# A change to a kernel

A Trainium2 kernel in raw Bass. Each change is traced through the code before it is run; then its result is given, and at the end why.

## The inputs

From the reference program:

~~~python
D_MODEL = 1024
BATCH = 1
SEQ = 256
DEPTH = 2
DEC_BATCH = 8
DEC_SEQ = 8
PAST_LEN = 2048
PAGE_SIZE = 128
BRANCH_W = D_MODEL // 2
H_A = 4
DH_A = BRANCH_W // H_A
H_B = 4
DH_B = BRANCH_W // H_B
H_C = 4
DH_C = BRANCH_W // H_C
W_D = BRANCH_W
CONV_W = 3
N_BRANCH = 4
D_FF = 4 * D_MODEL
CHUNK = 64
ROPE_BASE = 10000.0
LN_EPS = 1e-5
NEG_BIG = -1e30
GATE_CLAMP = 1.0 - 1e-6
ALPHA = (2 * DEPTH) ** 0.25
BETA = (8 * DEPTH) ** -0.25
SPLIT_SIZES = (BRANCH_W,) * 4 + (H_A, H_A) + (BRANCH_W,) * 4 + (BRANCH_W,) * 4 + (BRANCH_W,) * 3
P_IN = 15 * BRANCH_W + 2 * H_A
kernel_name = 'hybrid_mlstm_ret_hgrn2_conv_step'
_drawn_inputs = setup_inputs
def setup_inputs(seed: int = 0) -> dict:
    key = jax.random.key(seed)
    ks = jax.random.split(key, 32)
    f32 = jnp.float32
    nrm = lambda k, s: jax.random.normal(k, s, f32)
    return {
        'x_prompt': nrm(ks[0], (BATCH, SEQ, D_MODEL)),
        'x_sample': nrm(ks[1], (DEC_BATCH, DEC_SEQ, D_MODEL)),
        'state_mlstm_C': 0.5 * nrm(ks[2], (DEPTH, DEC_BATCH, H_A, DH_A, DH_A)),
        'state_mlstm_n': 0.5 * nrm(ks[3], (DEPTH, DEC_BATCH, H_A, DH_A)),
        'state_mlstm_m': 2.0 + nrm(ks[4], (DEPTH, DEC_BATCH, H_A)),
        'state_ret': nrm(ks[5], (DEPTH, DEC_BATCH, H_B, DH_B, DH_B)),
        'state_hgrn': 0.5 * nrm(ks[6], (DEPTH, DEC_BATCH, H_C, DH_C, DH_C)),
        'state_conv': nrm(ks[7], (DEPTH, DEC_BATCH, CONV_W - 1, W_D)),
        'w_in': nrm(ks[8], (DEPTH, D_MODEL, P_IN)) * D_MODEL ** -0.5,
        'b_mlstm_gate': jnp.concatenate([0.1 * nrm(ks[9], (DEPTH, H_A)),
                                         jnp.linspace(3.0, 6.0, H_A, dtype=f32)[None, :] + 0.1 * nrm(ks[10], (DEPTH, H_A))], axis=-1),
        'norm_a': 1.0 + 0.05 * nrm(ks[11], (DEPTH, BRANCH_W)),
        'norm_b': 1.0 + 0.05 * nrm(ks[12], (DEPTH, BRANCH_W)),
        'norm_c': 1.0 + 0.05 * nrm(ks[13], (DEPTH, BRANCH_W)),
        'lb_c': 0.5 * nrm(ks[14], (DEPTH, H_C * DH_C)),
        'conv_w': nrm(ks[15], (DEPTH, CONV_W, W_D)) * CONV_W ** -0.5,
        'w_branch': nrm(ks[16], (DEPTH, N_BRANCH, BRANCH_W, D_MODEL)) * (BRANCH_W ** -0.5 * BETA),
        'w_gate': nrm(ks[17], (DEPTH, D_MODEL, N_BRANCH * D_MODEL)) * D_MODEL ** -0.5,
        'b_gate': 0.1 * nrm(ks[18], (DEPTH, N_BRANCH * D_MODEL)),
        'w_out': nrm(ks[19], (DEPTH, D_MODEL, D_MODEL)) * (D_MODEL ** -0.5 * BETA),
        'ln1_g': 1.0 + 0.05 * nrm(ks[20], (DEPTH, D_MODEL)),
        'ln1_b': 0.02 * nrm(ks[21], (DEPTH, D_MODEL)),
        'ln2_g': 1.0 + 0.05 * nrm(ks[22], (DEPTH, D_MODEL)),
        'ln2_b': 0.02 * nrm(ks[23], (DEPTH, D_MODEL)),
        'w_up': nrm(ks[24], (DEPTH, D_MODEL, D_FF)) * D_MODEL ** -0.5,
        'w_down': nrm(ks[25], (DEPTH, D_FF, D_MODEL)) * (D_FF ** -0.5 * BETA),
    }
def setup_inputs(seed=0):
    import zlib
    import numpy as np
    out = dict(_drawn_inputs(seed))
    spreads = {}
    factors = {'norm_a': 8.0, 'norm_b': 8.0, 'norm_c': 8.0, 'b_gate': 7.052}
    for name, (base, spread) in spreads.items():
        noise = np.random.default_rng([zlib.crc32(name.encode()), seed]).standard_normal(out[name].shape)
        drawn = base * np.exp(spread * noise) if base else spread * noise
        out[name] = __import__('jax').numpy.asarray(drawn.astype(out[name].dtype))
    for name, factor in factors.items():
        out[name] = (out[name] * factor).astype(out[name].dtype)
    return out
~~~

## The kernel

This version passes the check below. Parts that the changes do not touch are left out, as marked.

~~~python
from contextlib import ExitStack
import concourse.bass as bass
from concourse import mybir
ALU = mybir.AluOpType
ACT = mybir.ActivationFunctionType
F32 = mybir.dt.float32
F32R = mybir.dt.float32r
BF16 = mybir.dt.bfloat16
U32 = mybir.dt.uint32
P = 128
DEPTH, SEQ, NB, DS = 2, 256, 8, 8
NS = NB * DS
T = SEQ + NS
H = 4
DM = 1024
KD = DM // P
KF = 4 * KD
ALPHA = (2 * DEPTH) ** 0.25
KSCALE = float(P) ** -0.5
EPS = 1e-5
CLAMP = 1.0 - 1e-6
NEG = -1e30
SP4 = 448
TILES = ((0, P), (P, P), (SEQ, NS))
RING = 3
BANKS = 3
LEVELS = (4, 8, 16, 32, 64)
PN, PCW, PBG, PLN, PLB = 0, 12, 24, 56, 88
NPAR = 92
def const_layout():
    at, off = {}, 0
    for name, n in (("ident", P), ("perm", P), ("tri", P), ("trib", P), ("diag", P), ("lv4", P), ("lv8", P),
                    ("lv16", P), ("lv32", P), ("lv64", P), ("dtab", H * 320), ("inter", H * NS),
                    ("toend", H * 2), ("seqmask", NB), ("vmask", H * NB), ("cos", T), ("sin", T),
                    ("scan", T), ("sel", H * P)):
        at[name] = (off, n)
        off += n
    return at, off
CONST_AT, NCONST = const_layout()
def slots_of_layer():
    s = []
    for kind in ("vC", "fC", "qC", "gC", "vA", "qA", "kA", "oA", "ifA", "cD", "xD", "bD"):
        s += [("in", kind, h) for h in range(1 if kind == "ifA" else H)]
    def mixed(n):
        for half in range(2):
            for m in range(4):
                s.append(("gate", n, 4 * half + m))
            for m in range(2):
                s.append(("br", n, 4 * half + 2 * m))
    mixed("C")
    for kind in ("vB", "qB", "kB", "gB"):
# ... lines 52 to 59 left out
SLOTS = slots_of_layer()
NSLOT = len(SLOTS)
IN_COL = {"ifA": 2048, "qA": 0, "kA": 512, "vA": 1024, "oA": 1536, "qB": 2056, "kB": 2568, "vB": 3080, "gB": 3592,
          "qC": 4104, "fC": 4616, "vC": 5128, "gC": 5640, "xD": 6152, "bD": 6664, "cD": 7176}
BRANCH = {"A": 0, "B": 1, "C": 2, "D": 3}
Y_PAIR = {"C": 0, "A": 1, "B": 0, "D": 1}
MIXERS = "CAB"
def tiles_of_layer():
    t = []
    for i, (kind, a, b) in enumerate(SLOTS):
        if kind == "br":
            t += [("br", a, b), ("br", a, b + 1)]
        elif kind != "down" or b == 3:
            t.append((kind, a, b))
        if turns_values(i):
            t.append(("vt", *SLOTS[i - 1][1:]))
    return t
def turns_values(i):
    return i > 0 and SLOTS[i - 1][0] == "in" and SLOTS[i - 1][1][0] == "v"
def sigmoids(tile):
    return tile[0] == "gate" or tile[0] == "in" and tile[1] in ("fC", "qC", "gC", "oA", "gB")
def frees(tile):
    kind, a, _ = tile
    if kind in ("gate", "vt"):
        return "act"
    return "dve" if kind != "in" or a in ("fC", "qC", "gC", "gB", "xD") else "act"
def hi_engine(c):
    return "dve" if c >= RING and sigmoids(SLOTS[(c - RING) % NSLOT]) else "act"
LTILES = tiles_of_layer()
NTILE = len(LTILES)
def freed(engine, n):
    full, rest = divmod(n, NTILE)
    per = sum(frees(t) == engine for t in LTILES)
    return full * per + sum(frees(t) == engine for t in LTILES[:rest])
def rounded(engine, n):
    return sum(hi_engine(c) == engine for c in range(n))
BEFORE = "before"
PHASES = {
# ... lines 98 to 105 left out
    "b_rope": (("pe", ("fin", -1, 1)), ("dve", 0)),
    "b_score": (("pe", ("b_rope", 0, 1)), ("dve", 0)),
    "numC": (("pe", ("fin", -1, 1)), ("act", (0, ("fin", -1, 3))), ("dve", 0)),
    "numA": (("pe", (("a_score", 0, 3), ("fin", -1, 2))), ("act", 0), ("dve", 0), ("dve", 1), ("act", 3)),
    "numB": (("pe", (("b_score", 0, 1), ("fin", -1, 2))), ("act", (0, ("fin", -1, 3))), ("dve", 0)),
    "b_mean": (("pe", ("num", 0, 1)), ("dve", 0), ("act", 1)),
    "finC": (("pe", (("num", 0, 1), ("num", 0, 2))), ("dve", 0), ("act", (0, ("fin", -1, 3))), ("dve", 2)),
    "finA": (("pe", ("num", 0, 4)), ("dve", 0), ("act", (0, ("fin", -1, 3))), ("dve", 2)),
    "finB": (("pe", (("b_mean", 0, 2), ("num", 0, 2))), ("dve", 0), ("act", (0, ("fin", -1, 3))), ("dve", 2)),
    "conv": (("dve", BEFORE),),
    "d_split": (("dve", BEFORE),),
}
COST = {"c_log": 1, "c_first": 1, "c_level": 2, "c_last": 3, "a_gate": 1, "a_cum": 1, "a_row": 2,
        "a_score": 2, "b_rope": 2, "b_score": 1, "numC": 1, "numA": 3, "numB": 1, "b_mean": 1,
        "finC": 2, "finA": 1, "finB": 1}
def phases(stage, n):
    return PHASES[stage if stage in PHASES else stage + n]
def schedule_of_layer():
    index = {s: i for i, s in enumerate(SLOTS)}
    last = lambda kind: index[("in", kind, H - 1)]
    chain = [("c_log", "C", h, last("fC") + 1) for h in range(2)]
# ... lines 127 to 129 left out
        chain += [("num", "C", h, 0), ("fin", "C", h, 0)]
    chain += [("a_gate", "A", 0, index[("in", "ifA", 0)] + 1), ("a_cum", "A", 0, 0), ("a_row", "A", 0, 0)]
    for h in range(H):
        chain += [("a_score", "A", h, 0), ("num", "A", h, 0), ("fin", "A", h, 0)]
    for h in range(H):
        chain += [("b_rope", "B", h, last("gB") + 1), ("b_score", "B", h, 0), ("num", "B", h, 0),
                  ("b_mean", "B", h, 0), ("fin", "B", h, last("gB") + 1)]
    before = {index[("gate", "C", 0)]: "C", index[("br", "A", 0)]: "A", index[("br", "B", 0)]: "B"}
# ... lines 138 to 154 left out
SCHEDULE = schedule_of_layer()
def phase_counts():
    done = {"pe": 0, "act": 0, "dve": 0}
# ... lines 158 to 163 left out
        _, stage, n, h = item
# ... lines 165 to 187 left out
PHASE_TABLE, PHASES_PER_LAYER = phase_counts()
def stages_behind(i):
    found, at = [], None
    for item, rows in zip(SCHEDULE, PHASE_TABLE):
        if item[0] == "slot":
            at = item[1]
        elif at == i:
            found.append((*item[1:], rows))
    return found
def mixer_end(n):
    return max(rows[-1][2] for item, rows in zip(SCHEDULE, PHASE_TABLE)
               if item[0] == "mix" and item[2] == n and item[1] in ("fin", "d_split"))
def tiles_in(i):
    kind, _, b = SLOTS[i]
    return 2 if kind == "br" else int(kind != "down" or b == 3) + turns_values(i)
def slot_of_tile():
    return [i for i in range(NSLOT) for _ in range(tiles_in(i))]
TILE_SLOT = slot_of_tile()
def ends_norm(i):
    return {("out", KD - 1, 0): 0, ("down", KD - 1, 3): 1}.get(SLOTS[i])
def norm_input(i):
    kind, a, b = SLOTS[i]
    if kind == "out":
        return a, 0
    return (a, 1) if kind == "down" and b == 3 else (None, None)
def paired(i):
    return i == 1 or SLOTS[i] == ("up", 1, 0)
HALF = KD // 2
SHIFT_DVE = 3
HEADS_PER_LAYER = 3 * H
def trunk(nc, w, x, cst, par, ifb, st, n0, m0, cb, y_out, sp_out, ss_out, n_out, m_out, c_out):
    with ExitStack() as ctx:
        def sb(name, shape, dt=F32, where=ctx):
            return where.enter_context(nc.sbuf_tensor(name, shape, dt))
        def sem(name):
            return ctx.enter_context(nc.semaphore(name))
        xh = sb("xh", [P, KD, T], F32R)
        xl = sb("xl", [P, KD, T], F32R)
# ... lines 226 to 241 left out
        mix = sb("mix", [P, KD, T])
# ... lines 243 to 250 left out
        hh = sb("hh", [P, T])
        sq = sb("sq", [P, T])
# ... lines 253 to 277 left out
        gps = [ctx.enter_context(nc.psum_tensor(f"gps{i}", [P, 512], F32)) for i in range(BANKS)]
        xp = [ctx.enter_context(nc.psum_tensor(f"xp{i}", [P, 512], F32)) for i in range(5)]
        def c_(name, rows=P):
            off, n = CONST_AT[name]
            return con[0:rows, off:off + n]
# ... lines 283 to 288 left out
        tile_free = {"act": sem("tile_free_act"), "dve": sem("tile_free_dve")}
# ... lines 290 to 296 left out
        ln_half, ln_center, ln_sq, ln_sqsum = sem("ln_half"), sem("ln_center"), sem("ln_sq"), sem("ln_sqsum")
# ... lines 298 to 303 left out
        def q_of(n, h):
            return (za if n == "A" else zc)[:, 0, h, :]
        def k_of(n, h):
            return (za if n == "A" else zc)[:, 1, h, :]
        def v_of(n, h, tile):
            rows = TILES[tile][1]
            return (va if n == "A" else vc)[0:rows, h, tile, :]
        def state_of(n, h):
            return H * MIXERS.index(n) + h if n in MIXERS else None
        def blocks(ap, lo, hi, m):
            return ap[:, :, lo:hi].rearrange("p h (b two m) -> p h b two m", two=2, m=m)
        def per_seq(ap):
            return ap.rearrange("p (b t) -> p b t", t=DS)
        def sample_u(h):
            return ud[:, h, SEQ + 2:SEQ + 2 + NB * (DS + 2)].rearrange("p (b t) -> p b t", t=DS + 2)
        def follow(eng, layer, waits):
            for e, count in waits:
                count = layer * PHASES_PER_LAYER[e] + max(count, 0)
                if count:
                    eng.wait_ge(mix_done[e], count)
        def settled(eng, layer, tile, i):
            n = layer * NTILE + tile - tiles_in(i)
            for e in ("act", "dve"):
                if freed(e, n):
                    eng.wait_ge(tile_free[e], freed(e, n))
        @block.sync
        def _(sp):
            sp.dma_start(raw[:, 0, :, :], w[0, 0]).then_inc(raw_in[0], 16)
            for i in range(KD // 2):
                sp.dma_start(mix[:, 2 * i:2 * i + 2, :], x[:, 2 * i:2 * i + 2, :]).then_inc(x_in[i], 16)
            for c in range(1, RING):
                sp.dma_start(raw[:, c, :, :], w[0, c]).then_inc(raw_in[c], 16)
# ... lines 336 to 369 left out
            for m in range(KD):
                sp.wait_ge(y_ready, m + 1)
                sp.dma_start(y_out[:, m, :], mix[:, m, :]).then_inc(y_sent, 16)
            sp.wait_ge(y_sent, 16 * KD)
            sp.wait_ge(s_out, 32 * DEPTH * HEADS_PER_LAYER)
# ... lines 375 to 381 left out
            def shift(q):
                pool.wait_ge(ln_shift, 2 * q + 1)
                for m in range(SHIFT_DVE, KD):
                    pool.wait_ge(ln_sq, KD * q + m + 1)
                    nc.gpsimd.tensor_tensor(mix[:, m, :], mix[:, m, :], sq[:, :], ALU.subtract).then_inc(ln_shifted, 1)
# ... lines 387 to 394 left out
        def _(act):
            nc.scalar.preload_act_table_set("natural_log_exp_and_others")
            chain = [0]
            def link(ins):
                chain[0] += 1
                ins.then_inc(act_chain, 1)
                act.wait_ge(act_chain, chain[0])
            def split_hi(c):
                if c >= DEPTH * NSLOT or hi_engine(c) != "act":
                    return
                act.wait_ge(raw_in[c % RING], 16 * (c // RING + 1))
                if c >= RING:
                    act.wait_ge(slot_done, c - RING + 1)
                nc.scalar.activation(whi[:, c % RING, :, :], raw[:, c % RING, :, :],
                                     ACT.Copy).then_inc(hi_done["act"], 1)
            def evict(layer, i):
                g = layer * NTILE + i
                kind, a, b = LTILES[i]
                bank = gps[g % BANKS]
                ps = bank[:, 0:T]
                t = tt[:, g % BANKS, :]
                if kind in ("br", "out", "down") or a == "xD":
                    return
                act.wait_ge(slot_done, layer * NSLOT + TILE_SLOT[i] + 1)
                free = tile_free["act"]
                if kind == "vt":
                    v = va if a == "vA" else vc
                    nc.scalar.activation(v[:, b, 0:2, :], bank[:, 0:2 * P].rearrange("p (a c) -> p a c", a=2), ACT.Copy)
                    nc.scalar.activation(v[0:NS, b, 2, :], bank[0:NS, 2 * P:3 * P], ACT.Copy).then_inc(free, 1)
                elif kind == "up":
                    nc.scalar.activation(t, ps, ACT.Relu).then_inc(act_part, 1)
                elif sigmoids(LTILES[i]):
                    if kind == "gate":
                        j = KD * BRANCH[a] + b
                        link(nc.scalar.activation(t, ps, ACT.Abs, bias=prm[:, layer, PBG + j:PBG + j + 1]))
                    else:
                        link(nc.scalar.activation(t, ps, ACT.Abs))
                    link(nc.scalar.activation(t, t, ACT.Exp, scale=-1.0))
                    nc.scalar.activation(t, t, ACT.Ln, bias=1.0).then_inc(act_part, 1)
                elif a[0] == "v":
                    nc.scalar.activation(vf[:, b % 2, :], ps, ACT.Copy).then_inc(free, 1)
                elif a == "ifA":
                    nc.scalar.activation(iff_fm[:, :], bank[0:2 * H, 0:T], ACT.Identity,
                                         bias=bif[:, layer:layer + 1]).then_inc(free, 1)
                elif a in ("qA", "kA", "qB", "kB"):
                    dst = (q_of if a[0] == "q" else k_of)(a[1], b)
                    nc.scalar.activation(dst, ps, ACT.Copy, scale=KSCALE if a[0] == "k" else 1.0).then_inc(free, 1)
                else:
                    nc.scalar.activation(bd[:, b, :], ps, ACT.Copy).then_inc(free, 1)
            def evict_second(layer, i):
                if not sigmoids(LTILES[i]):
                    return
                g = layer * NTILE + i
                kind, a, b = LTILES[i]
                t = tt[:, g % BANKS, :]
                seconds[0] += 1
                act.wait_ge(dve_part, seconds[0])
                if kind == "gate":
                    nc.scalar.activation(gt[:, b % 4, :], t, ACT.Exp).then_inc(tile_free["act"], 1)
                elif a == "oA":
                    nc.scalar.activation(za[:, 2, b, :], t, ACT.Exp).then_inc(tile_free["act"], 1)
                else:
                    nc.scalar.activation(t, t, ACT.Exp, scale=-1.0 if a == "fC" else 1.0).then_inc(act_part, 1)
            def phase(stage, n, h, k, layer, done):
# ... lines 459 to 490 left out
                    else:
                        nc.scalar.activation(sq[:, :], xp[3][:, 0:T], ACT.Square)
                        done(nc.scalar.activation(hh[:, :], xp[3][:, 0:T], ACT.Copy))
                elif stage == "num":
                    done(nc.scalar.activation(sq[:, :], hh[:, :], ACT.Square))
                elif stage == "b_mean":
                    done(nc.scalar.activation(sq[:, :], hh[:, :], ACT.Square))
                elif stage == "fin":
                    link(nc.scalar.activation(rs[:, :], xp[4][:, 0:T], ACT.Ln, scale=1.0 / P, bias=eps[:, 0:1]))
                    done(nc.scalar.activation(rs[:, :], rs[:, :], ACT.Exp, scale=-0.5))
            def squares(layer, which, m):
                for j in {HALF: range(3), HALF + 1: range(3, HALF + 2)}.get(m, range(m, m + 1) if m > HALF else ()):
                    e = KD * (2 * layer + which) + j
                    act.wait_ge(ln_center, e + 1)
                    if j >= BANKS:
                        act.wait_ge(ln_added, (KD - 2) * (2 * layer + which) + max(j - BANKS, 1))
                    nc.scalar.activation(tt[:, j % BANKS, :], mix[:, j, :], ACT.Square).then_inc(ln_sq, 1)
            def layer_norm(layer, which):
                q = 2 * layer + which
                act.wait_ge(ln_mean, q + 1)
                nc.scalar.activation(sq[:, :], xp[1][:, 0:T], ACT.Copy, scale=1.0 / KD).then_inc(ln_shift, 1)
                nc.scalar.activation(hh[:, :], xp[1][:, 0:T], ACT.Square, scale=1.0 / KD).then_inc(ln_shift, 1)
                act.wait_ge(ln_var, q + 1)
                link(nc.scalar.activation(rs[:, :], rs[:, :], ACT.Ln, bias=eps[:, 0:1]))
                nc.scalar.activation(rs[:, :], rs[:, :], ACT.Exp, scale=-0.5).then_inc(ln_rstd, 1)
                for m in range(KD):
                    act.wait_ge(ln_scaled, KD * q + m + 1)
                    bias = prm[:, layer, PLN + 16 * which + 8 + m:PLN + 16 * which + 9 + m]
                    if q == 2 * DEPTH - 1:
                        nc.scalar.activation(mix[:, m, :], mix[:, m, :], ACT.Identity, bias=bias).then_inc(y_ready, 1)
                    else:
                        nc.scalar.activation(xh[:, m, :], mix[:, m, :], ACT.Identity, bias=bias).then_inc(x_hi, 1)
            split_hi(0)
            for k in range(KD):
                act.wait_ge(x_in[k // 2], 16)
                nc.scalar.activation(xh[:, k, :], mix[:, k, :], ACT.Copy).then_inc(x_hi, 1)
            split_hi(1)
            split_hi(2)
            seconds = [0]
            for layer in range(DEPTH):
                tile = 0
                for item, rows in zip(SCHEDULE, PHASE_TABLE):
                    if item[0] == "slot":
                        slot_i = item[1]
                        for i in range(tile - tiles_in(slot_i - 1) if slot_i else 0, tile):
                            evict_second(layer, i)
                        split_hi(layer * NSLOT + slot_i + RING)
                        for _ in range(tiles_in(item[1])):
                            evict(layer, tile)
                            tile += 1
                        if layer == 0 and slot_i == H - 1:
                            act.wait_ge(setup_lb, 1)
                            nc.scalar.activation(oml[:, 1, :], oml[:, 0, :], ACT.Exp).then_inc(setup_act, 1)
                            act.wait_ge(setup_dve, 1)
# ... lines 545 to 558 left out
        def _(dve):
            V = nc.vector
            chain = [0]
            def link(ins):
                chain[0] += 1
                ins.then_inc(dve_chain, 1)
                dve.wait_ge(dve_chain, chain[0])
            for k in range(KD):
                dve.wait_ge(x_hi, k + 1)
                V.tensor_tensor(xl[:, k, :], mix[:, k, :], xh[:, k, :].bitcast(F32), ALU.subtract).then_inc(x_lo, 1)
            dve.wait_ge(ident_in, 16)
            dve.wait_ge(const_in, 48)
            V.tensor_copy(negb[:, :], ee[:, :])
            V.tensor_copy(idb[:, :], ident)
            V.memset(eps[:, :], EPS)
            V.tensor_tensor(oml[:, 0, :], prm[:, 1, PLB:PLB + H], prm[:, 0, PLB:PLB + H], ALU.subtract).then_inc(setup_lb, 1)
            dve.wait_ge(setup_act, 1)
            link(V.tensor_scalar_add(oml[:, 1, :], oml[:, 1, :], 1.0))
# ... lines 577 to 580 left out
            def split_hi(c):
                if c >= DEPTH * NSLOT or hi_engine(c) != "dve":
                    return
                dve.wait_ge(raw_in[c % RING], 16 * (c // RING + 1))
                dve.wait_ge(slot_done, c - RING + 1) if c >= RING else None
                V.tensor_copy(whi[:, c % RING, :, :], raw[:, c % RING, :, :]).then_inc(hi_done["dve"], 1)
            def evict_second(layer, i):
                kind, a, b = LTILES[i]
                if not sigmoids(LTILES[i]) or kind == "gate" or a == "oA":
                    return
                g = layer * NTILE + i
                t = tt[:, g % BANKS, :]
                act_parts[0] += 1
                dve.wait_ge(act_part, act_parts[0])
                if a == "fC":
                    V.tensor_scalar(zc[:, 1, b, :], t, oml[:, layer, b:b + 1], None, ALU.mult).then_inc(tile_free["dve"], 1)
                else:
                    V.tensor_tensor(zc[:, 0 if a == "qC" else 3, b, :], gps[g % BANKS][:, 0:T], t,
                                    ALU.mult).then_inc(tile_free["dve"], 1)
            def evict(layer, i):
                g = layer * NTILE + i
                kind, a, b = LTILES[i]
                if frees(LTILES[i]) != "dve" and not sigmoids(LTILES[i]):
                    return
                ps = gps[g % BANKS][:, 0:T]
                t = tt[:, g % BANKS, :]
                free = tile_free["dve"]
                if kind in ("br", "out", "down") or a == "xD":
                    dve.wait_ge(slot_done, layer * NSLOT + TILE_SLOT[i] + 1)
                else:
                    act_parts[0] += 1
                    dve.wait_ge(act_part, act_parts[0])
                if kind == "up":
                    link(V.tensor_tensor(t, t, t, ALU.mult))
                    link(V.tensor_copy(ah[:, a, :], t))
                    V.tensor_tensor(al[:, a, :], t, ah[:, a, :].bitcast(F32), ALU.subtract).then_inc(free, 1)
                elif kind in ("out", "down"):
                    link(V.scalar_tensor_tensor(out=mix[:, a, :], in0=xh[:, a, :].bitcast(F32), scalar=ALPHA, in1=ps,
                                                op0=ALU.mult, op1=ALU.add))
                    V.scalar_tensor_tensor(out=mix[:, a, :], in0=xl[:, a, :].bitcast(F32), scalar=ALPHA,
                                           in1=mix[:, a, :], op0=ALU.mult, op1=ALU.add).then_inc(free, 1)
                elif kind == "gate":
                    j = KD * BRANCH[a] + b
                    link(V.tensor_scalar(gt[:, b % 4, :], ps, prm[:, layer, PBG + j:PBG + j + 1], 0.0, ALU.add, ALU.min))
                    V.tensor_tensor(t, gt[:, b % 4, :], t, ALU.subtract).then_inc(dve_part, 1)
                elif kind == "br":
                    if a == "C":
                        V.tensor_tensor(mix[:, b, :], ps, gt[:, b % 4, :], ALU.mult).then_inc(free, 1)
                    else:
                        link(V.tensor_tensor(t, ps, gt[:, b % 4, :], ALU.mult))
                        V.tensor_tensor(mix[:, b, :], mix[:, b, :], t, ALU.add).then_inc(free, 1)
                elif a == "xD":
                    V.memset(ud[:, b, 0:2], 0.0)
                    V.tensor_tensor(ud[:, b, 2:2 + SEQ], ps[:, 0:SEQ], bd[:, b, 0:SEQ], ALU.mult)
                    V.tensor_copy(sample_u(b)[:, :, 0:2], cbs[:, layer, b, :, :])
                    V.tensor_tensor(sample_u(b)[:, :, 2:2 + DS], per_seq(ps[:, SEQ:T]), per_seq(bd[:, b, SEQ:T]),
                                    ALU.mult).then_inc(free, 1)
                elif a == "fC":
                    V.scalar_tensor_tensor(out=t, in0=ps, scalar=0.0, in1=t, op0=ALU.max, op1=ALU.add).then_inc(dve_part, 1)
                else:
                    V.scalar_tensor_tensor(out=t, in0=ps, scalar=0.0, in1=t, op0=ALU.min,
                                           op1=ALU.subtract).then_inc(dve_part, 1)
            def split_mix(m):
                V.tensor_copy(ah[:, m, :], mix[:, m, :]).then_inc(mix_split, 1)
                splits[0] += 1
                dve.wait_ge(mix_split, splits[0])
                V.tensor_tensor(al[:, m, :], mix[:, m, :], ah[:, m, :].bitcast(F32), ALU.subtract).then_inc(mix_split, 1)
                splits[0] += 1
            def spans(m):
                return [(0, SEQ)] + ([(SEQ, T)] if m == DS // 2 else [])
            def distances(m, buf):
                for lo, hi in spans(m):
                    b = blocks(zc[:, 2, :, :], lo, hi, m)
                    z = blocks(z12[:, buf, :, :], lo, hi, m)
                    mid = b[:, :, :, 0, m - 1:m].to_broadcast([P, H, (hi - lo) // (2 * m), m])
                    V.tensor_tensor(z[:, :, :, 0, :], mid, b[:, :, :, 0, :], ALU.subtract)
                    last = V.tensor_tensor(z[:, :, :, 1, :], b[:, :, :, 1, :], mid, ALU.subtract)
                return last
            def apply_qk(m, buf):
                for lo, hi in spans(m):
                    z = blocks(z12[:, buf, :, :], lo, hi, m)
                    q = blocks(zc[:, 0, :, :], lo, hi, m)
                    k = blocks(zc[:, 1, :, :], lo, hi, m)
                    V.tensor_tensor(z[:, :, :, 0, :], z[:, :, :, 0, :], k[:, :, :, 0, :], ALU.mult)
                    last = V.tensor_tensor(z[:, :, :, 1, :], z[:, :, :, 1, :], q[:, :, :, 1, :], ALU.mult)
                return last
# ... lines 667 to 669 left out
                def late(ap, width):
                    if not level:
                        return ap
                    return ap.rearrange("p (b two m) -> p b two m", two=2, m=m)[:, :, 1, :]
# ... lines 674 to 687 left out
            def phase(stage, n, h, k, layer, done):
# ... lines 689 to 763 left out
                    V.tensor_tensor(pt[:, h, 0:256], xp[1][:, 0:256], d[:, 0:256], ALU.mult)
                    V.tensor_tensor(pt[:, h, 256:384], xp[1][:, 256:384], d[:, 0:128], ALU.mult)
                    done(V.tensor_tensor(pt[0:NS, h, 384:SP4], xp[1][0:NS, 384:SP4], d[0:NS, 256:320], ALU.mult))
                elif stage == "num" and k == 3:
                    link(V.tensor_tensor(sq[:, :], sq[:, :], xp[2][:, 0:T], ALU.max))
                    link(V.reciprocal(sq[:, :], sq[:, :]))
                    done(V.tensor_tensor(hh[:, :], xp[3][:, 0:T], sq[:, :], ALU.mult))
                elif stage == "num":
                    if n == "A":
                        ends, mask = (ee[:, 255:256], ee[:, 383:384]), ee[0:NS, 384 + DS - 1:SP4:DS]
                    elif n == "B":
# ... lines 775 to 826 left out
            def split_y(n, h, y):
                pair = Y_PAIR[n]
                link(V.tensor_copy(yh[:, pair, h, :], y))
                return V.tensor_tensor(yl[:, pair, h, :], y, yh[:, pair, h, :].bitcast(F32), ALU.subtract)
            def add_block(layer, which, m):
                total = hh if m < HALF else sq
                first = m in (1, HALF + 1)
                ins = V.tensor_tensor(total[:, :], mix[:, m - 1, :] if first else total[:, :], mix[:, m, :], ALU.add)
                if m in (HALF - 1, KD - 2):
                    ins.then_inc(ln_sum, 1)
                else:
                    link(ins)
            def add_squares(layer, which, blocks_):
                q = 2 * layer + which
                for j in blocks_:
                    dve.wait_ge(ln_sq, KD * q + j + 1)
                    if j > 1:
                        dve.wait_ge(ln_added, (KD - 2) * q + j - 1)
                    V.tensor_tensor(rs[:, :], tt[:, 0, :] if j == 1 else rs[:, :], tt[:, j % BANKS, :],
                                    ALU.add).then_inc(ln_added, 1)
            def center(layer, which, m):
                q = 2 * layer + which
                if m == HALF:
                    dve.wait_ge(ln_half, q + 1)
                for j in range(HALF + 1) if m == HALF else (m,):
                    V.scalar_tensor_tensor(out=mix[:, j, :], in0=xp[0][:, 0:T], scalar=-1.0 / HALF, in1=mix[:, j, :],
                                           op0=ALU.mult, op1=ALU.add).then_inc(ln_center, 1)
                if m == HALF + 1:
                    dve.wait_ge(ln_center, KD * q + m + 1)
                    add_block(layer, which, m)
                    add_squares(layer, which, (1, 2))
                elif m == HALF + 2:
                    dve.wait_ge(ln_center, KD * q + m + 1)
                    add_block(layer, which, m)
                    add_squares(layer, which, (3, 4, 5))
                elif m == HALF + 3:
                    add_squares(layer, which, (6,))
            def layer_norm(layer, which):
                q = 2 * layer + which
                dve.wait_ge(ln_shift, 2 * (q + 1))
                dve.wait_ge(ln_sqsum, q + 1)
                V.scalar_tensor_tensor(out=rs[:, :], in0=xp[2][:, 0:T], scalar=1.0 / DM, in1=hh[:, :],
                                       op0=ALU.mult, op1=ALU.subtract).then_inc(ln_var, 1)
                for m in range(SHIFT_DVE):
                    last = V.tensor_tensor(mix[:, m, :], mix[:, m, :], sq[:, :], ALU.subtract)
                link(last)
                dve.wait_ge(ln_rstd, q + 1)
                last = q == 2 * DEPTH - 1
                for m in range(KD):
                    if m >= SHIFT_DVE:
                        dve.wait_ge(ln_shifted, (KD - SHIFT_DVE) * q + m - SHIFT_DVE + 1)
                    gain = prm[:, layer, PLN + 16 * which + m:PLN + 16 * which + m + 1]
                    V.scalar_tensor_tensor(out=mix[:, m, :], in0=mix[:, m, :], scalar=gain, in1=rs[:, :],
                                           op0=ALU.mult, op1=ALU.mult).then_inc(ln_scaled, 1)
                    if m and not last:
                        low_part(layer, which, q, m - 1)
                if not last:
                    low_part(layer, which, q, KD - 1)
            def low_part(layer, which, q, m):
                bias = prm[:, layer, PLN + 16 * which + 8 + m:PLN + 16 * which + 9 + m]
                dve.wait_ge(x_hi, KD * (q + 1) + m + 1)
                V.scalar_tensor_tensor(out=xl[:, m, :], in0=mix[:, m, :], scalar=bias, in1=xh[:, m, :].bitcast(F32),
                                       op0=ALU.add, op1=ALU.subtract).then_inc(x_lo, 1)
            act_parts, splits = [0], [0]
            dve.wait_ge(setup_pool, 1)
            for layer in range(DEPTH):
                tile = 0
                for item, rows in zip(SCHEDULE, PHASE_TABLE):
                    if item[0] == "slot":
                        slot_i = item[1]
                        for i in range(tile - tiles_in(slot_i - 1) if slot_i else 0, tile):
                            evict_second(layer, i)
                        split_hi(layer * NSLOT + slot_i + RING)
                        for _ in range(tiles_in(item[1])):
                            if frees(LTILES[tile]) == "dve":
                                n_free = freed("dve", layer * NTILE + tile - (sigmoids(LTILES[tile - 1]) if tile else 0))
                                if n_free:
                                    dve.wait_ge(tile_free["dve"], n_free)
                                if LTILES[tile][0] == "br":
                                    dve.wait_ge(tile_free["act"], freed("act", layer * NTILE + tile))
                            evict(layer, tile)
                            tile += 1
                            if LTILES[tile - 1][0:2] == ("br", "B"):
                                dve.wait_ge(tile_free["dve"], freed("dve", layer * NTILE + tile))
                                split_mix(LTILES[tile - 1][2])
                        m, which = norm_input(slot_i)
                        if m is not None and m:
                            dve.wait_ge(tile_free["dve"], freed("dve", layer * NTILE + tile))
                            if m < HALF:
                                add_block(layer, which, m)
# ... lines 917 to 929 left out
        def _(pe):
            M = nc.tensor.matmul
            def dense(out, hi, lo, xhi, xlo, start, stop):
                M(out, hi, xhi, start=start, stop=False)
                M(out, hi, xlo, start=False, stop=False)
                return M(out, lo, xhi, start=False, stop=stop)
            def tile_bank(layer, i):
                g = layer * NTILE + i
                if g >= BANKS:
                    e = frees(LTILES[(g - BANKS) % NTILE])
                    pe.wait_ge(tile_free[e], freed(e, g - BANKS + 1))
                return gps[g % BANKS]
            def pair(layer, i, tile):
# ... lines 943 to 955 left out
            def turn_values(layer, i, tile):
                bank = tile_bank(layer, tile + 1)
                if layer == 0 and i == 1:
                    pe.wait_ge(ident_in, 16)
                pe.wait_ge(tile_free["act"], freed("act", layer * NTILE + tile))
                return turn(bank, vf[:, SLOTS[i - 1][2] % 2, :])
            def slot(layer, i, tile):
# ... lines 963 to 981 left out
                for k in range(KD):
                    if kind == "down":
                        f = KD * b + k
                        if a == 0:
                            up = LTILES.index(("up", f, 0))
                            pe.wait_ge(tile_free["dve"], freed("dve", layer * NTILE + up + 1))
                        xhi, xlo = ah[:, f, :], al[:, f, :]
                        first, end = f == 0, f == KF - 1
# ... lines 990 to 1003 left out
            def half_mean(layer, which):
                q = 2 * layer + which
                pe.wait_ge(ln_sum, 2 * q + 1)
                M(xp[0][:, 0:T], ones[:, 1, :], hh[:, :], start=True, stop=True).then_inc(ln_half, 1)
            def layer_norm(layer, which):
                q = 2 * layer + which
                pe.wait_ge(ln_sum, 2 * q + 2)
                M(xp[1][:, 0:T], ones[:, 1, :], sq[:, :], start=True, stop=False)
                pe.wait_ge(ln_center, KD * (q + 1))
                M(xp[1][:, 0:T], ones[:, 1, :], mix[:, KD - 1, :], start=False, stop=True).then_inc(ln_mean, 1)
                pe.wait_ge(ln_added, (KD - 2) * (q + 1))
                M(xp[2][:, 0:T], ones[:, 0, :], rs[:, :], start=True, stop=False)
                pe.wait_ge(ln_sq, KD * (q + 1))
                M(xp[2][:, 0:T], ones[:, 0, :], tt[:, (KD - 1) % BANKS, :], start=False, stop=True).then_inc(ln_sqsum, 1)
            def turn(out_bank, src):
                for i, (lo, n) in enumerate(TILES):
                    last = nc.tensor.transpose(out_bank[0:n, i * P:(i + 1) * P], src[:, lo:lo + n], ident)
                return last
            def scores(bank, n, h):
                q, k = q_of(n, h), k_of(n, h)
                M(bank[:, 0:256], k[:, 0:P], q[:, 0:SEQ], start=True, stop=False, skip_group_check=True)
                M(bank[:, 256:384], k[:, P:SEQ], q[:, P:SEQ], start=False, stop=False, skip_group_check=True)
                return M(bank[0:NS, 384:SP4], k[:, SEQ:T], q[:, SEQ:T], start=False, stop=True, skip_group_check=True)
            def weigh(bank, lhs, h):
                M(bank[:, 0:256], lhs(0), pt[:, h, 0:256], start=True, stop=False, skip_group_check=True)
                M(bank[:, P:SEQ], lhs(1), pt[:, h, 256:384], start=False, stop=False, skip_group_check=True)
                return M(bank[:, SEQ:T], lhs(2), pt[0:NS, h, 384:SP4], start=False, stop=False, skip_group_check=True)
# ... lines 1031 to 1140 left out
    def put(name, value, rows=P):
        off, n = CONST_AT[name]
        c[:rows, off:off + n] = np.asarray(value).reshape(rows, n)
# ... lines 1144 to 1182 left out
def kernel(x_prompt, x_sample, state_mlstm_C, state_mlstm_n, state_mlstm_m, state_ret, state_hgrn, state_conv,
# ... lines 1184 to 1192 left out
    for layer in range(DEPTH):
        for i, (kind, p, q) in enumerate(SLOTS):
# ... lines 1195 to 1225 left out
    for name, v in (("w", w), ("x", x), ("cst", constants()), ("par", par), ("ifb", ifb), ("st", st), ("n0", n0),
# ... lines 1227 to 1229 left out
        args.append(nc.dram_tensor("in_" + name, v.shape, F32, kind="ExternalInput").ap())
    outs = {"y": (P, KD, T), "sp": (DEPTH, HEADS_PER_LAYER, P, P), "ss": (DEPTH, HEADS_PER_LAYER, P, NB, P),
            "n": (DEPTH, P, H, 1 + NB), "m": (DEPTH, H, 1 + NB), "c": (DEPTH, P, H, 1 + NB, 2)}
    for name, shape in outs.items():
        args.append(nc.dram_tensor("out_" + name, shape, F32, kind="ExternalOutput").ap())
# ... lines 1235 to 1248 left out
~~~

## The check

Each version is built for the chip and then run in the instruction-level simulator with its race detector on. The run must end, and the outputs must be finite and agree with the reference within bounds. A version can fail by a data race, a semaphore race, a deadlock, NaN or inf, wrong values, a read of memory that it has not written, or a refusal by the build. The simulator fills memory that was never written with NaN and refuses most reads of bytes that still belong to an earlier tile. The race detector takes semaphore waits and drains, with what follows from them, as order. Queue order serves between TensorE's matmuls and transposes, except in the row-tile case below; on another engine it does not order a compute instruction's write after an earlier compute instruction's read, whatever the distance. It also counts as data races, when nothing orders them, two engines on one PSUM bank and 32-partition quadrant, reads included; two matmuls from different row tiles of one tiling mode into one bank and quadrant; and two Pool instructions in which different Q7 cores both read or both write the same 16 partitions, the cores being counted from each operand's start partition. A wait on an engine's compute instruction covers its earlier compute instructions. Most reads of SBUF or PSUM bytes last written under another tensor's name are refused, padding included.

## Change 1, to the kernel above

~~~diff
--- before.py
+++ after.py
@@ -78,6 +78,8 @@
     return i > 0 and SLOTS[i - 1][0] == "in" and SLOTS[i - 1][1][0] == "v"
 def sigmoids(tile):
     return tile[0] == "gate" or tile[0] == "in" and tile[1] in ("fC", "qC", "gC", "oA", "gB")
+def crossed(i):
+    return i > 0 and all(SLOTS[j][0] == "gate" or SLOTS[j][0] == "in" and sigmoids(SLOTS[j]) for j in (i - 1, i))
 def frees(tile):
     kind, a, _ = tile
     if kind in ("gate", "vt"):
@@ -106,17 +108,18 @@
     "b_rope": (("pe", ("fin", -1, 1)), ("dve", 0)),
     "b_score": (("pe", ("b_rope", 0, 1)), ("dve", 0)),
     "numC": (("pe", ("fin", -1, 1)), ("act", (0, ("fin", -1, 3))), ("dve", 0)),
-    "numA": (("pe", (("a_score", 0, 3), ("fin", -1, 2))), ("act", 0), ("dve", 0), ("dve", 1), ("act", 3)),
+    "numA": (("pe", (("a_score", 0, 3), ("fin", -1, 2))), ("act", 0), ("dve", 1)),
+    "a_sq": (("act", ("num", 0, 2)), ("dve", ("num", 0, 0))),
     "numB": (("pe", (("b_score", 0, 1), ("fin", -1, 2))), ("act", (0, ("fin", -1, 3))), ("dve", 0)),
     "b_mean": (("pe", ("num", 0, 1)), ("dve", 0), ("act", 1)),
     "finC": (("pe", (("num", 0, 1), ("num", 0, 2))), ("dve", 0), ("act", (0, ("fin", -1, 3))), ("dve", 2)),
-    "finA": (("pe", ("num", 0, 4)), ("dve", 0), ("act", (0, ("fin", -1, 3))), ("dve", 2)),
+    "finA": (("pe", (("a_sq", 0, 0), ("a_sq", 0, 1))), ("dve", 0), ("act", (0, ("fin", -1, 3))), ("dve", 2)),
     "finB": (("pe", (("b_mean", 0, 2), ("num", 0, 2))), ("dve", 0), ("act", (0, ("fin", -1, 3))), ("dve", 2)),
     "conv": (("dve", BEFORE),),
     "d_split": (("dve", BEFORE),),
 }
-COST = {"c_log": 1, "c_first": 1, "c_level": 2, "c_last": 3, "a_gate": 1, "a_cum": 1, "a_row": 2,
-        "a_score": 2, "b_rope": 2, "b_score": 1, "numC": 1, "numA": 3, "numB": 1, "b_mean": 1,
+COST = {"c_log": 1, "c_first": 1, "c_level": 2, "c_last": 4, "a_gate": 1, "a_cum": 1, "a_row": 3,
+        "a_score": 2, "b_rope": 2, "b_score": 1, "numC": 1, "numA": 2, "a_sq": 1, "numB": 1, "b_mean": 1,
         "finC": 2, "finA": 1, "finB": 1}
 def phases(stage, n):
     return PHASES[stage if stage in PHASES else stage + n]
@@ -130,7 +133,7 @@
         chain += [("num", "C", h, 0), ("fin", "C", h, 0)]
     chain += [("a_gate", "A", 0, index[("in", "ifA", 0)] + 1), ("a_cum", "A", 0, 0), ("a_row", "A", 0, 0)]
     for h in range(H):
-        chain += [("a_score", "A", h, 0), ("num", "A", h, 0), ("fin", "A", h, 0)]
+        chain += [("a_score", "A", h, 0), ("num", "A", h, 0), ("a_sq", "A", h, 0), ("fin", "A", h, 0)]
     for h in range(H):
         chain += [("b_rope", "B", h, last("gB") + 1), ("b_score", "B", h, 0), ("num", "B", h, 0),
                   ("b_mean", "B", h, 0), ("fin", "B", h, last("gB") + 1)]
@@ -321,6 +324,12 @@
                 count = layer * PHASES_PER_LAYER[e] + max(count, 0)
                 if count:
                     eng.wait_ge(mix_done[e], count)
+        def centered(eng, layer, which, m):
+            if m <= HALF:
+                eng.wait_ge(ln_center, (HALF + 2) * (2 * layer + which) + m + 1)
+            else:
+                t = LTILES.index(("down", m, 3) if which else ("out", m, 0))
+                eng.wait_ge(tile_free["dve"], freed("dve", layer * NTILE + t + 1))
         def settled(eng, layer, tile, i):
             n = layer * NTILE + tile - tiles_in(i)
             for e in ("act", "dve"):
@@ -491,9 +500,7 @@
                     else:
                         nc.scalar.activation(sq[:, :], xp[3][:, 0:T], ACT.Square)
                         done(nc.scalar.activation(hh[:, :], xp[3][:, 0:T], ACT.Copy))
-                elif stage == "num":
-                    done(nc.scalar.activation(sq[:, :], hh[:, :], ACT.Square))
-                elif stage == "b_mean":
+                elif stage in ("a_sq", "b_mean"):
                     done(nc.scalar.activation(sq[:, :], hh[:, :], ACT.Square))
                 elif stage == "fin":
                     link(nc.scalar.activation(rs[:, :], xp[4][:, 0:T], ACT.Ln, scale=1.0 / P, bias=eps[:, 0:1]))
@@ -501,7 +508,7 @@
             def squares(layer, which, m):
                 for j in {HALF: range(3), HALF + 1: range(3, HALF + 2)}.get(m, range(m, m + 1) if m > HALF else ()):
                     e = KD * (2 * layer + which) + j
-                    act.wait_ge(ln_center, e + 1)
+                    centered(act, layer, which, j)
                     if j >= BANKS:
                         act.wait_ge(ln_added, (KD - 2) * (2 * layer + which) + max(j - BANKS, 1))
                     nc.scalar.activation(tt[:, j % BANKS, :], mix[:, j, :], ACT.Square).then_inc(ln_sq, 1)
@@ -532,12 +539,17 @@
                 for item, rows in zip(SCHEDULE, PHASE_TABLE):
                     if item[0] == "slot":
                         slot_i = item[1]
-                        for i in range(tile - tiles_in(slot_i - 1) if slot_i else 0, tile):
-                            evict_second(layer, i)
+                        earlier = range(tile - tiles_in(slot_i - 1) if slot_i else 0, tile)
+                        if not crossed(slot_i):
+                            for i in earlier:
+                                evict_second(layer, i)
                         split_hi(layer * NSLOT + slot_i + RING)
                         for _ in range(tiles_in(item[1])):
                             evict(layer, tile)
                             tile += 1
+                        if crossed(slot_i):
+                            for i in earlier:
+                                evict_second(layer, i)
                         if layer == 0 and slot_i == H - 1:
                             act.wait_ge(setup_lb, 1)
                             nc.scalar.activation(oml[:, 1, :], oml[:, 0, :], ACT.Exp).then_inc(setup_act, 1)
@@ -605,6 +617,13 @@
                 ps = gps[g % BANKS][:, 0:T]
                 t = tt[:, g % BANKS, :]
                 free = tile_free["dve"]
+                if kind in ("out", "down"):
+                    link(V.tensor_tensor(mix[:, a, :], xh[:, a, :].bitcast(F32), xl[:, a, :].bitcast(F32), ALU.add))
+                    if a > HALF:
+                        link(V.scalar_tensor_tensor(out=mix[:, a, :], in0=mix[:, a, :], scalar=ALPHA, in1=hh[:, :],
+                                                    op0=ALU.mult, op1=ALU.subtract))
+                    else:
+                        link(V.tensor_scalar(mix[:, a, :], mix[:, a, :], ALPHA, None, ALU.mult))
                 if kind in ("br", "out", "down") or a == "xD":
                     dve.wait_ge(slot_done, layer * NSLOT + TILE_SLOT[i] + 1)
                 else:
@@ -615,10 +634,7 @@
                     link(V.tensor_copy(ah[:, a, :], t))
                     V.tensor_tensor(al[:, a, :], t, ah[:, a, :].bitcast(F32), ALU.subtract).then_inc(free, 1)
                 elif kind in ("out", "down"):
-                    link(V.scalar_tensor_tensor(out=mix[:, a, :], in0=xh[:, a, :].bitcast(F32), scalar=ALPHA, in1=ps,
-                                                op0=ALU.mult, op1=ALU.add))
-                    V.scalar_tensor_tensor(out=mix[:, a, :], in0=xl[:, a, :].bitcast(F32), scalar=ALPHA,
-                                           in1=mix[:, a, :], op0=ALU.mult, op1=ALU.add).then_inc(free, 1)
+                    V.tensor_tensor(mix[:, a, :], mix[:, a, :], ps, ALU.add).then_inc(free, 1)
                 elif kind == "gate":
                     j = KD * BRANCH[a] + b
                     link(V.tensor_scalar(gt[:, b % 4, :], ps, prm[:, layer, PBG + j:PBG + j + 1], 0.0, ALU.add, ALU.min))
@@ -764,11 +780,11 @@
                     V.tensor_tensor(pt[:, h, 0:256], xp[1][:, 0:256], d[:, 0:256], ALU.mult)
                     V.tensor_tensor(pt[:, h, 256:384], xp[1][:, 256:384], d[:, 0:128], ALU.mult)
                     done(V.tensor_tensor(pt[0:NS, h, 384:SP4], xp[1][0:NS, 384:SP4], d[0:NS, 256:320], ALU.mult))
-                elif stage == "num" and k == 3:
+                elif stage == "num" and n == "A":
                     link(V.tensor_tensor(sq[:, :], sq[:, :], xp[2][:, 0:T], ALU.max))
                     link(V.reciprocal(sq[:, :], sq[:, :]))
                     done(V.tensor_tensor(hh[:, :], xp[3][:, 0:T], sq[:, :], ALU.mult))
-                elif stage == "num":
+                elif stage in ("num", "a_sq"):
                     if n == "A":
                         ends, mask = (ee[:, 255:256], ee[:, 383:384]), ee[0:NS, 384 + DS - 1:SP4:DS]
                     elif n == "B":
@@ -848,18 +864,15 @@
                 q = 2 * layer + which
                 if m == HALF:
                     dve.wait_ge(ln_half, q + 1)
-                for j in range(HALF + 1) if m == HALF else (m,):
-                    V.scalar_tensor_tensor(out=mix[:, j, :], in0=xp[0][:, 0:T], scalar=-1.0 / HALF, in1=mix[:, j, :],
-                                           op0=ALU.mult, op1=ALU.add).then_inc(ln_center, 1)
-                if m == HALF + 1:
-                    dve.wait_ge(ln_center, KD * q + m + 1)
+                    for j in range(HALF + 1):
+                        V.scalar_tensor_tensor(out=mix[:, j, :], in0=xp[0][:, 0:T], scalar=-1.0 / HALF, in1=mix[:, j, :],
+                                               op0=ALU.mult, op1=ALU.add).then_inc(ln_center, 1)
+                    V.tensor_scalar(hh[:, :], xp[0][:, 0:T], 1.0 / HALF, None, ALU.mult).then_inc(ln_center, 1)
+                    dve.wait_ge(ln_center, (HALF + 2) * (q + 1))
+                elif m < KD - 1:
                     add_block(layer, which, m)
-                    add_squares(layer, which, (1, 2))
-                elif m == HALF + 2:
-                    dve.wait_ge(ln_center, KD * q + m + 1)
-                    add_block(layer, which, m)
-                    add_squares(layer, which, (3, 4, 5))
-                elif m == HALF + 3:
+                    add_squares(layer, which, (1, 2) if m == HALF + 1 else (3, 4, 5))
+                else:
                     add_squares(layer, which, (6,))
             def layer_norm(layer, which):
                 q = 2 * layer + which
@@ -894,8 +907,10 @@
                 for item, rows in zip(SCHEDULE, PHASE_TABLE):
                     if item[0] == "slot":
                         slot_i = item[1]
-                        for i in range(tile - tiles_in(slot_i - 1) if slot_i else 0, tile):
-                            evict_second(layer, i)
+                        earlier = range(tile - tiles_in(slot_i - 1) if slot_i else 0, tile)
+                        if not crossed(slot_i):
+                            for i in earlier:
+                                evict_second(layer, i)
                         split_hi(layer * NSLOT + slot_i + RING)
                         for _ in range(tiles_in(item[1])):
                             if frees(LTILES[tile]) == "dve":
@@ -909,6 +924,9 @@
                             if LTILES[tile - 1][0:2] == ("br", "B"):
                                 dve.wait_ge(tile_free["dve"], freed("dve", layer * NTILE + tile))
                                 split_mix(LTILES[tile - 1][2])
+                        if crossed(slot_i):
+                            for i in earlier:
+                                evict_second(layer, i)
                         m, which = norm_input(slot_i)
                         if m is not None and m:
                             dve.wait_ge(tile_free["dve"], freed("dve", layer * NTILE + tile))
@@ -1009,7 +1027,7 @@
                 q = 2 * layer + which
                 pe.wait_ge(ln_sum, 2 * q + 2)
                 M(xp[1][:, 0:T], ones[:, 1, :], sq[:, :], start=True, stop=False)
-                pe.wait_ge(ln_center, KD * (q + 1))
+                centered(pe, layer, which, KD - 1)
                 M(xp[1][:, 0:T], ones[:, 1, :], mix[:, KD - 1, :], start=False, stop=True).then_inc(ln_mean, 1)
                 pe.wait_ge(ln_added, (KD - 2) * (q + 1))
                 M(xp[2][:, 0:T], ones[:, 0, :], rs[:, :], start=True, stop=False)
~~~

### Trace

1. Hunks in order.
- `crossed(i)`: new schedule predicate over `SLOTS`.
- `PHASES`: `numA` shrinks from five rows to three. A new `a_sq` has an ACT row and a DVE row. `finA`'s PE row waits on both.
- `COST`: `c_last` 4, `a_row` 3, `numA` 2, `a_sq` 1. The chain gains `a_sq`.
- `centered`: new wait on `ln_center` (stride HALF+2) or on `tile_free["dve"]`.
- ACT `phase`: the Square moves to `a_sq`. `squares` uses `centered`.
- ACT and DVE slot loops: `evict_second` of the earlier slot moves behind `evict` when crossed.
- DVE `evict` for out/down: `mix` is prefilled before `slot_done`, with `hh` subtracted for a > 4.
- DVE `phase`: the `hh` computation is now the whole of `num` for A, and the state part runs in `a_sq`.
- `center`: only m = 4 centers, and it adds a write of the mean into `hh`.
- PE `layer_norm`: `centered` replaces the `ln_center` wait.

2. Does `crossed` ever meet a two-tile slot? `turns_values(i)` needs SLOTS[i-1] of kind v, which is not a sigmoid, and `br` is neither gate nor in. Crossed slots i-1 and i therefore hold sigmoid tiles. At qC0, `earlier` is normally the tile of fC3. At fC0 the previous slot is vC3, so it is not crossed. Tile indexing holds.

3. Do the `act_part` counts still pair? At crossed fC1, ACT issues Abs/Exp/Ln for fC1 (increment n+1), then the second of fC0 (n+2). DVE `evict` takes count n+1 for fC1, then `evict_second` takes n+2 for fC0. For gates, ACT's second increments `tile_free["act"]` and DVE's second returns at once, so neither counts. `dve_part`: DVE's evict of fC0 was issued at slot fC0, and ACT's `seconds[0]` names exactly that increment. The orders agree.

4. Can crossing lock the banks? Slot i writes bank g%3 after tile g-3 is freed. The second of g-3 runs no later than slot i-2, so it does not need slot i. Slot i+1 needs tile i-2, seconded at slot i-1. DVE before fC1: `n_free` uses `tile - sigmoids(LTILES[tile-1])`, leaving out fC0, whose increment now comes later. That exclusion avoids a self-wait. `split_hi(slot_i+3)` waits for `slot_done` of slot i only, which needs none of the postponed seconds. Around gate 7 to `br`, the slot is uncrossed, so the gate's Exp precedes the wait on `tile_free["act"]`.

5. Are tt, gt and gps safe? Tiles i and i-1 use different banks of three. ACT rewrites tt[g%3] at g+3 only after `slot_done`, itself behind `tile_free` of g. DVE reading gps[(i-1)%3] for qC meets ACT on gps[i%3]; PE cannot enter bank i-1 before its free. Gate 4 rewrites gt[0] after its PE slot has waited for the tile three back, br 1, which covers br 0's read. Mixer stages behind slot i still come after the seconds in both streams, so the `tile_free` wait of `settled` before `c_log` covers fC3 without waiting on its own queue.
How PE interleaves stages (`slot`) is left out; no conclusion is drawn from it.

6. Is the early write of mix[a] ordered for out? The old `slot_done` wait implied that `split_mix` had finished. Now the first access is a write of mix[0], last read by `split_mix(0)`'s subtraction. `split_mix(1)` waits on `mix_split` 3, which covers count 2, and `n_free` before out 0 covers earlier DVE work too. For mix[7], out 0's `link` waits cover `split_mix(7)`. ACT does not read `mix` here.

7. The same for down. mix[0] was read by ACT's Identity; `low_part` waits on `x_hi` for every m. DVE's own `low_part` reads and `xl` writes are covered by the links of the up tiles. Pool's writes to mix[3..7] were met by `ln_shifted`. `xh` was awaited through `x_hi`. Every early operand is ready.

8. Is the arithmetic equal? For a ≤ 4 it is (xh+xl)·ALPHA + ps. For a = 5 it is (xh+xl)·ALPHA − hh + ps, with hh = xp[0]/4, the same mean subtracted from mix[0..4]. Each step is a `link` before the next read. All SBUF operands are fp32 views, and only `ps` is PSUM in the last add, so the one-PSUM-input rule of the Trainium skill's PSUM page is kept.

9. Who owns `hh` between? `add_block` m = 3 writes the sum, PE `half_mean` reads it, and DVE waits `ln_half` before centering and overwriting it. The `ln_center` increments are 5+1 = 6, and the wait is `(HALF + 2) * (q + 1)`: 6 for q=0, 24 for q=3. Evict 5, 6 and 7 then read it. ACT's later write of `hh` in `layer_norm` follows `ln_mean`, which follows PE's wait for tile 7's `tile_free["dve"]`; that covers DVE's reads.

10. Do the norm counts hold? `centered` for j=0 at q=1 waits 7, the first increment of that norm; j=4 waits 11. For j=5 it waits for out 5 or down (5,3), both present as tile keys. `add_block(5)` reads mix[4], awaited by the `ln_center` total, and mix[5], awaited by the printed `tile_free` wait after evict. At m=5 ACT's j=3 needs `ln_added` 6q+1, supplied by DVE's `add_squares((1, 2))`, which needs only squares 0..2. j=5 needs 6q+2, also supplied. At m=7 the square 6 and the PE read of mix[7] have their tile waits. No cycle forms.

11. `numA`: PE 0, ACT 1 waits 0, DVE 2 waits 1. DVE reads `sq`, xp[2], xp[3] after ACT, hence also after PE. It writes `hh` behind two links, which cover `fin`'s earlier DVE read. `a_sq` row 0 waits `("num", 0, 2)` before squaring `hh` over `sq`. Row 1, the state part, is behind `("num", 0, 0)`. Its ACT neighbour Square touches SBUF only, so no PSUM bank is shared. `finA`'s PE waits both rows; formerly ACT row 4 waited DVE row 3, covering row 2. No edge is lost.
The state lines, other row references in `PHASES` and `phase_counts` are left out.

12. `COST` moves stages among slots. Every phase dependency is computed from the table for all three engines, and `before` still names the slots by which mixers must finish. The placement loop is left out.

13. No fault was found in the printed lines. The riskiest new access is the prefill write of mix[a] before `slot_done`, closed by `dve.wait_ge(mix_split, splits[0])` and the links, with `hh`'s reuse closed by the `ln_half` wait. The remaining doubt lies in the unseen scheduling and state lines. The forecast is a pass.

Verdict before the run: it passes the check (chance of passing: 80 in 100).

### Result

The version deadlocked.

~~~text
DeadlockException: Deadlock detected!
simulate(): machine quiescent with 64 timeline(s) still parked — deadlock:
  core 0 I-1779: parked on SemWait { wait: SyncWait { sync_type: semaphore, id: 111, ant_name: Some("slot_done"), wait_mode: sem_ge_imm, wait_value: Some(7), wait_reg: None }, receive_overhead_ns: 8 }
  core 0 I-4317: parked on SemWait { wait: SyncWait { sync_type: semaphore, id: 115, ant_name: Some("tile_free_dve"), wait_mode: sem_ge_imm, wait_value: Some(1), wait_reg: None }, receive_overhead_ns: 11 }
[cut]
~~~

## Trying a fix

The cut message shows waits for `slot_done` 7 and `tile_free_dve` 1. Slot 4 holds two tiles, fC0 (7) and the turned values of vC3 (8); fC1 is tile 9 in slot 5. `crossed(5)` puts `evict_second` of fC0 behind `evict` of fC1. But the DVE's `n_free` before fC1 drops tile 8 only if it is a sigmoid tile. It is a "vt", so `freed("dve", 9)` is 1: the DVE waits for fC0's own increment, which it issues later. PE needs that increment too, for fC2 (tile 10) in fC0's bank, so `slot_done` stays at 6. Step 4 assumed one tile per slot. The count must stop before every postponed tile, at `earlier.start`. Moving the seconds back would undo the crossing. Other printed crossed slots follow one-tile slots.

~~~diff
--- before.py
+++ after.py
@@ -915,5 +915,6 @@
                         for _ in range(tiles_in(item[1])):
                             if frees(LTILES[tile]) == "dve":
-                                n_free = freed("dve", layer * NTILE + tile - (sigmoids(LTILES[tile - 1]) if tile else 0))
+                                ready = earlier.start if crossed(slot_i) else tile - (sigmoids(LTILES[tile - 1]) if tile else 0)
+                                n_free = freed("dve", layer * NTILE + ready)
                                 if n_free:
                                     dve.wait_ge(tile_free["dve"], n_free)
~~~

At fC1 the count now stops at tile 7 and is 0 in layer 0, so the DVE reaches fC0's second part and frees PE's bank. Other crossed slots keep their counts. The shorter wait leaves `tt` guarded by `act_part`, which follows `slot_done` and the bank's release. The remaining risk is what this early deadlock hid: the moved `a_sq` rows, the left-out state lines and users of `settled`, and the early writes of `mix`. Chance of passing: 77 in 100.

The patched version passed the check.

The pass confirms that stopping the count at `earlier.start` ends the self-wait; the patched version was not run on a chip. This cures the fault: fC1 uses another bank than fC0, and the crossing stays. Nothing of the change is given up and no order is added. The rest of the change passed only together with this line, so no other hunk is proven alone.

## Why change 1 failed

The rule comes from the code: a queue cannot pass a wait whose increment stands behind it on the same queue. Before the change `evict_second` of the earlier slot ran ahead of `evict`, so the same line waited only for increments already issued. The Trainium skill's PSUM page calls the VectorE queue strict FIFO, so a chip would hang too (not run).

The trace in hindsight. Step 2 went wrong. It read `turns_values(i)` rightly as needing a v slot at i-1, which shows that a crossed slot i holds one tile, but it extended this to slot i-1, whose second tile depends on `SLOTS[i - 2]`. It noted that slot 4 is not crossed, yet slot 5 is, and its `earlier` covers two tiles.

Step 4 then said that the line leaves out fC0 before fC1, which takes `LTILES[tile - 1]` to be fC0. `tiles_of_layer` appends ("vt", ...) after the fC0 tile. Numbering the tiles of slots 0 to 5 as 0; 1, 2; 3, 4; 5, 6; 7, 8; 9 and evaluating `freed("dve", 9)` would have shown the wait before any run.

Step 4's claim that the second of g-3 runs no later than slot i-2 also fails here: tile 7 is seconded at slot 5, and tile 10 is in slot 6. Slot 5 still comes before slot 6, so this alone would not block the banks. The counts of step 3 pair, but in the failing version the queue never reached the second that they count. In the patched version it does.

To carry over. When a queue's increments are moved behind a later tile's waits, evaluate every wait threshold on that queue at the first moved trip with real tile indices, above all where the preceding slot holds more than one tile.
